# A change to a kernel

A Trainium2 kernel in Tile. Each change is traced through the code before it is run; then its result is given, and at the end why.

## The inputs

From the reference program:

~~~python
D_MODEL = 1024
BATCH = 1
SEQ = 256
DEPTH = 2
GRID_W = 64
NORM_EPS = 1e-6
NA_HEADS = 8
NA_HEAD_DIM = 64
NA_WIDTH = NA_HEADS * NA_HEAD_DIM
NA_KH_MAX = 8
NA_KW = 16
SSD_D_INNER = D_MODEL
SSD_HEAD_DIM = 64
SSD_HEADS = SSD_D_INNER // SSD_HEAD_DIM
SSD_GROUPS = 4
SSD_STATE = 128
SSD_CONV = 4
SSD_CHUNK = 128
SSD_CONV_DIM = SSD_D_INNER + 2 * SSD_GROUPS * SSD_STATE
DT_MIN = 0.001
DT_MAX = 0.1
EVEN_SPLITS = [NA_WIDTH, 2 * NA_WIDTH, 3 * NA_WIDTH,
               3 * NA_WIDTH + SSD_D_INNER,
               3 * NA_WIDTH + SSD_D_INNER + SSD_CONV_DIM]
EVEN_IN_WIDTH = 3 * NA_WIDTH + SSD_D_INNER + SSD_CONV_DIM + 2 * SSD_HEADS
EVEN_MIX_WIDTH = NA_WIDTH + SSD_D_INNER
GQA_HEADS = 16
GQA_KV_HEADS = 4
GQA_HEAD_DIM = 64
GQA_Q_WIDTH = GQA_HEADS * GQA_HEAD_DIM
GQA_KV_WIDTH = GQA_KV_HEADS * GQA_HEAD_DIM
ODD_IN_WIDTH = GQA_Q_WIDTH + 2 * GQA_KV_WIDTH
ROPE_THETA = 10000.0
Q_BLOCK = 128
FFN_HIDDEN = -(-8 * D_MODEL // (3 * 256)) * 256
N_ODD = DEPTH // 2
def setup_inputs(seed=0):
    out = dict(first_inputs(seed))
    for name, value in second_inputs(seed + 1).items():
        if name != "x":
            out[name + "_2"] = value
    return out
def setup_inputs(seed=0):
    import zlib
    import numpy as np
    out = dict(_drawn_inputs(seed))
    spreads = {}
    factors = {'na_q_norm': 8.0,
     'na_k_norm': 8.0,
     'na_rel_bias': 8.0,
     'ssd_conv_b': 4.103,
     'ssd_D': 6.524,
     'ssd_out_norm': 3.158,
     'odd_mix_norm': 8.0,
     'gqa_q_norm': 8.0,
     'gqa_k_norm': 8.0,
     'ffn_norm': 2.9,
     'g_attn_grp_2': 21.872,
     'g_pool_grp_2': 22.448,
     'g_ple_2': 20.202,
     'g_mix_pre_2': 8.0,
     'pool_scale_2': 8.0,
     'g_mix_post_2': 8.0,
     'g_ffn_pre_2': 8.0,
     'g_ffn_post_2': 8.0}
    for name, (base, spread) in spreads.items():
        noise = np.random.default_rng([zlib.crc32(name.encode()), seed]).standard_normal(out[name].shape)
        drawn = base * np.exp(spread * noise) if base else spread * noise
        out[name] = __import__('jax').numpy.asarray(drawn.astype(out[name].dtype))
    for name, factor in factors.items():
        out[name] = (out[name] * factor).astype(out[name].dtype)
    return out
~~~

## The kernel

This version passes the check below. Parts that the changes do not touch are left out, as marked.

~~~python
import math
from contextlib import ExitStack
import concourse.bass as bass
import concourse.tile as tile
from concourse import mybir
from concourse._compat import with_exitstack
F32 = mybir.dt.float32
F32R = mybir.dt.float32r
I32 = mybir.dt.int32
AF = mybir.ActivationFunctionType
ALU = mybir.AluOpType
AX = mybir.AxisListType
PSUM = bass.MemoryType.PSUM
P = 128
D = 1024
T = 256
NT = 2
KD = 8
FF = 2816
FC = 11
FK = 22
EPS = 1e-6
NEG = -1.0e30
PV = {}
# ... lines 25 to 32 left out
NPV = _o
BV = {}
# ... lines 35 to 38 left out
NBV = _o
CV = {}
# ... lines 41 to 47 left out
NCV = _o
@with_exitstack
def model_kernel(ctx, tc, a, out, stop=None):
    nc = tc.nc
    vec, act, pe, gp = nc.vector, nc.scalar, nc.tensor, nc.gpsimd
    cpool = ctx.enter_context(tc.tile_pool(name="cpool", bufs=1))
    wraw = ctx.enter_context(tc.tile_pool(name="wraw", bufs=3))
    wsp = ctx.enter_context(tc.tile_pool(name="wsp", bufs=6))
    sm = ctx.enter_context(tc.tile_pool(name="sm", bufs=2))
    ps = ctx.enter_context(tc.tile_pool(name="ps", bufs=4, space=PSUM))
    x = [cpool.tile([P, D], F32, tag=f"x{t}", name=f"x{t}") for t in range(NT)]
    pv = cpool.tile([P, NPV], F32, tag="pv", name="pv")
    cst = cpool.tile([P, NCV], F32, tag="cst", name="cst")
    bv = cpool.tile([P, NBV], F32, tag="bv", name="bv")
    def pcol(name, i):
        o = PV[name][0] + i
        return pv[:, o:o + 1]
    def cc(name):
        return cst[:, CV[name][0]:CV[name][1]]
    def brow(name):
        return bv[:, BV[name][0]:BV[name][1]]
    ident = cc("ident")
    mhalf = cpool.tile([P, 16], F32, tag="mhalf", name="mhalf")
    gp.memset(mhalf, -0.5)
    def acc_tile(nm):
        return ps.tile([P, 512], F32, tag="acc", name=nm, bufs=4)
    def sc_tile(nm):
        return ps.tile([P, 512], F32, tag="sc", name=nm, bufs=2)
    def tp_tile(nm):
        return ps.tile([P, 512], F32, tag="tp", name=nm, bufs=2)
    def wload(src, k0, kn, nm, cols=512):
        raw = wraw.tile([P, 4, 512], F32, tag="raw", name=f"raw_{nm}_{k0}")
        nc.sync.dma_start(raw[:, 0:kn, 0:cols], src[:, k0:k0 + kn, :])
        res = []
        for i in range(0, kn, 2):
            n = min(2, kn - i)
            wh = wsp.tile([P, 2, 512], F32R, tag="wh", name=f"wh_{nm}_{k0 + i}")
            wl = wsp.tile([P, 2, 512], F32R, tag="wl", name=f"wl_{nm}_{k0 + i}")
            act.copy(wh[:, 0:n, 0:cols], raw[:, i:i + n, 0:cols])
            vec.tensor_tensor(out=wl[:, 0:n, 0:cols], in0=raw[:, i:i + n, 0:cols],
                              in1=wh[:, 0:n, 0:cols].bitcast(F32), op=ALU.subtract)
            for j in range(n):
                res.append((wh[:, j, 0:cols], wl[:, j, 0:cols]))
        return res
    def mm3(acc, x2, w2, start, stop):
        pe.matmul(acc, lhsT=x2[0], rhs=w2[0], start=start, stop=False)
        pe.matmul(acc, lhsT=x2[0], rhs=w2[1], start=False, stop=False)
        pe.matmul(acc, lhsT=x2[1], rhs=w2[0], start=False, stop=stop)
    later = []
    def defer(n, fn):
        later.append([n, fn])
    def tick():
        for e in later:
            e[0] -= 1
        for e in [e for e in later if e[0] <= 0]:
            later.remove(e)
            e[1]()
    def flush():
        while later:
            tick()
    def run(gen, n=None):
        while n is None or n > 0:
            try:
                next(gen)
            except StopIteration:
                return
            if n is not None:
                n -= 1
    def gemm(src, K, xf, done, nm, touter=0, kfirst=0, klast=None, accs=None, cols=512, pre=None):
        klast = K if klast is None else klast
        if accs is None:
            accs = [acc_tile(f"acc_{nm}_{t}") for t in range(NT)]
        pend = []
        for k0 in range(kfirst, klast, 4):
            kn = min(4, klast - k0)
            ws = pre[k0:k0 + kn] if pre is not None else wload(src, k0, kn, nm, cols)
            for i in range(kn):
                k = k0 + i
                if klast == K and k >= K - touter:
                    pend.append((k, ws[i]))
                    continue
                for t in range(NT):
                    mm3(accs[t][:, 0:cols], xf(k, t), ws[i], k == 0, k == K - 1)
                if k == K - 1:
                    for t in range(NT):
                        done(t, accs[t])
                tick()
                yield
        if pend:
            for t in range(NT):
                for k, w in pend:
                    mm3(accs[t][:, 0:cols], xf(k, t), w, k == 0, k == K - 1)
                done(t, accs[t])
                tick()
                yield
    def gp_rms(ss_ap, n, width, nm, r=None):
        ms = sm.tile([P, n], F32, tag="gms", name=f"ms_{nm}", bufs=4)
        if r is None:
            r = sm.tile([P, n], F32, tag="gr", name=f"r_{nm}", bufs=8)
        gp.tensor_scalar(out=ms, in0=ss_ap, scalar1=1.0 / width, scalar2=EPS, op0=ALU.mult, op1=ALU.add)
        gp.tensor_tensor(out=r, in0=ms, in1=mhalf[:, 0:n], op=ALU.pow)
        return r
    def sqsum(src, acc_ap, nm):
        j = sm.tile([P, 512], F32, tag="junk", name=f"junk_{nm}", bufs=1)
        act.activation(j[:, 0:src.shape[-1]], src, AF.Square, accum_out=acc_ap)
    def softplus(v, n, nm):
        nv = sm.tile([P, n], F32, tag="sp0", name=f"sp0_{nm}", bufs=1)
        e = sm.tile([P, n], F32, tag="sp1", name=f"sp1_{nm}", bufs=1)
        z = sm.tile([P, n], F32, tag="sp2", name=f"sp2_{nm}", bufs=1)
        q = sm.tile([P, n], F32, tag="sp3", name=f"sp3_{nm}", bufs=1)
        z2 = sm.tile([P, n], F32, tag="sp4", name=f"sp4_{nm}", bufs=1)
        vec.scalar_tensor_tensor(out=nv, in0=v, scalar=-1.0, in1=v, op0=ALU.mult, op1=ALU.min)
        act.activation(e, nv, AF.Exp)
        vec.tensor_scalar(out=z, in0=e, scalar1=2.0, scalar2=None, op0=ALU.add)
        vec.reciprocal(out=z, in_=z)
        vec.tensor_tensor(out=z, in0=z, in1=e, op=ALU.mult)
        vec.tensor_tensor(out=z2, in0=z, in1=z, op=ALU.mult)
        vec.tensor_scalar(out=q, in0=z2, scalar1=1.0 / 17.0, scalar2=None, op0=ALU.mult)
        for d in (15, 13, 11, 9, 7, 5, 3):
            vec.scalar_tensor_tensor(out=q, in0=q, scalar=1.0 / d, in1=z2, op0=ALU.add, op1=ALU.mult)
        vec.scalar_tensor_tensor(out=q, in0=q, scalar=1.0, in1=z, op0=ALU.add, op1=ALU.mult)
        vec.tensor_scalar(out=z2, in0=v, scalar1=0.0, scalar2=None, op0=ALU.max)
        vec.scalar_tensor_tensor(out=q, in0=q, scalar=2.0, in1=z2, op0=ALU.mult, op1=ALU.add)
        return q
    def split_T(src, t, dst, kbase, gname, g0, nm, n=4):
        tp = tp_tile(f"tp_{nm}")
        for j in range(n):
            pe.transpose(tp[:, j * P:(j + 1) * P], src[:, j * P:(j + 1) * P], ident)
        if gname is None:
            h = dst[0][:, t, kbase:kbase + n, :]
            l = dst[1][:, t, kbase:kbase + n, :]
            tv = tp[:, 0:n * P].rearrange("p (k c) -> p k c", k=n)
            act.copy(h, tv)
            vec.tensor_tensor(out=l, in0=tv, in1=h.bitcast(F32), op=ALU.subtract)
            return
        for j in range(n):
            tv = tp[:, j * P:(j + 1) * P]
            h = dst[0][:, t, kbase + j, :]
            l = dst[1][:, t, kbase + j, :]
            g = pcol(gname, g0 + j)
            act.activation(h, tv, AF.Copy, scale=g)
            vec.scalar_tensor_tensor(out=l, in0=tv, scalar=g, in1=h.bitcast(F32),
                                     op0=ALU.mult, op1=ALU.subtract)
    def xT_alloc(nm):
        return tuple(cpool.tile([P, NT, KD, P], F32R, tag=f"xT{s}", name=f"xT{s}_{nm}") for s in "hl")
    def xT_acc(xT):
        return lambda k, t: (xT[0][:, t, k, :], xT[1][:, t, k, :])
    class Prep:
        def __init__(self, gname, nm):
            self.g, self.nm = gname, nm
            self.xT = xT_alloc(nm)
            self.ss = [sm.tile([P, 2], F32, tag=f"ss{t}", name=f"ss{t}_{nm}") for t in range(NT)]
            self.r = [None, None]
            self.cnt = [0, 0]
        def half(self, n, t):
            xh = x[t][:, n * 512:(n + 1) * 512]
            split_T(xh, t, self.xT, 4 * n, self.g, 4 * n, f"{self.nm}_{n}_{t}")
            sqsum(xh, self.ss[t][:, n:n + 1], f"{self.nm}_{n}_{t}")
            self.cnt[t] += 1
            if self.cnt[t] == 2:
                s = sm.tile([P, 1], F32, tag="sst", name=f"sst_{self.nm}_{t}")
                gp.tensor_tensor(out=s, in0=self.ss[t][:, 0:1], in1=self.ss[t][:, 1:2], op=ALU.add)
                self.r[t] = gp_rms(s, 1, D, f"{self.nm}_{t}")
    def resid(n, t, acc):
        xh = x[t][:, n * 512:(n + 1) * 512]
        vec.tensor_tensor(out=xh, in0=acc, in1=xh, op=ALU.add)
    def ffn_up(pool, src, xT, r, nm, touter0=0):
        hT = []
        for c in range(FC):
            hh = pool.tile([P, NT, 2, P], F32R, tag=f"hh{c}", name=f"hh{c}_{nm}")
            hl = pool.tile([P, NT, 2, P], F32R, tag=f"hl{c}", name=f"hl{c}_{nm}")
            hT.append((hh, hl))
        rh, rc = [], []
        for t in range(NT):
            u = sm.tile([P, 1], F32, tag="rh", name=f"rh_{nm}_{t}", bufs=4)
            v = sm.tile([P, 1], F32, tag="rc", name=f"rc_{nm}_{t}", bufs=4)
            gp.tensor_scalar(out=u, in0=r[t], scalar1=0.5, scalar2=None, op0=ALU.mult)
            gp.tensor_tensor(out=v, in0=u, in1=r[t], op=ALU.mult)
            rh.append(u)
            rc.append(v)
        for c in range(FC):
            hids = [None, None]
            def done(t, acc, c=c, hids=hids):
                th = pool.tile([P, 256], F32, tag="th", name=f"th_{nm}_{c}_{t}", bufs=2)
                tg = pool.tile([P, 256], F32, tag="tg", name=f"tg_{nm}_{c}_{t}", bufs=2)
                hid = pool.tile([P, 256], F32, tag="hid", name=f"hid_{nm}_{c}_{t}", bufs=3)
                act.activation(th, acc[:, 0:256], AF.Tanh, scale=rh[t])
                vec.scalar_tensor_tensor(out=tg, in0=th, scalar=1.0, in1=acc[:, 0:256],
                                         op0=ALU.add, op1=ALU.mult)
                vec.scalar_tensor_tensor(out=hid, in0=acc[:, 256:512], scalar=rc[t], in1=tg,
                                         op0=ALU.mult, op1=ALU.mult)
                hids[t] = hid
                if t == 1:
                    tp = tp_tile(f"tph_{nm}_{c}")
                    tv = tp.rearrange("p (t k c) -> p t k c", t=2, k=2)
                    for tt in range(NT):
                        for j in range(2):
                            pe.transpose(tv[:, tt, j, :], hids[tt][:, j * P:(j + 1) * P], ident)
                    act.copy(hT[c][0], tv)
                    vec.tensor_tensor(out=hT[c][1], in0=tv, in1=hT[c][0].bitcast(F32), op=ALU.subtract)
            run(gemm(src[c], KD, xT_acc(xT), done, f"{nm}u{c}", touter=touter0 if c == 0 else 0))
        return lambda k, t: (hT[k // 2][0][:, t, k % 2, :], hT[k // 2][1][:, t, k % 2, :])
    def attn_unit(pool, nm, qk, nk, bias, vf, oap, after=None):
        KT = nk // P
        n = 2 * KT
        st = {}
        def scores():
            sc = sc_tile(f"sc_{nm}")
            sv = sc[:, 0:2 * nk].rearrange("p (h k) -> p h k", h=2)
            for h in range(2):
                qk(h, sv[:, h, :])
            p = pool.tile([P, 512], F32, tag="sp", name=f"p_{nm}", bufs=3)
            pvw = p[:, 0:2 * nk].rearrange("p (h k) -> p h k", h=2)
            src = sv
            if bias is not None:
                vec.tensor_tensor(out=pvw, in0=sv, in1=bias(), op=ALU.add)
                src = pvw
            mx = sm.tile([P, 2], F32, tag="mx", name=f"mx_{nm}", bufs=4)
            su = sm.tile([P, 2], F32, tag="su", name=f"su_{nm}", bufs=4)
            vec.tensor_reduce(out=mx, in_=src, axis=AX.X, op=ALU.max, negate=True)
            for h in range(2):
                act.activation(pvw[:, h, :], src[:, h, :], AF.Exp, bias=mx[:, h:h + 1],
                               accum_out=su[:, h:h + 1])
            vec.reciprocal(out=su, in_=su)
            st.update(p=p, su=su)
        def transposes():
            tp = tp_tile(f"pt_{nm}")
            for i in range(n):
                pe.transpose(tp[:, i * P:(i + 1) * P], st["p"][:, i * P:(i + 1) * P], ident)
            pT = pool.tile([P, 512], F32, tag="pT", name=f"pT_{nm}", bufs=2)
            act.copy(pT[:, 0:n * P], tp[:, 0:n * P])
            st["pT"] = pT
        def values():
            o = tp_tile(f"o_{nm}")
            ov = o[:, 0:128].rearrange("p (h d) -> p h d", h=2)
            for h in range(2):
                for kt in range(KT):
                    i = h * KT + kt
                    pe.matmul(ov[:, h, :], lhsT=st["pT"][:, i * P:(i + 1) * P], rhs=vf(h, kt),
                              start=kt == 0, stop=kt == KT - 1)
            vec.tensor_tensor(out=oap, in0=ov, in1=st["su"].unsqueeze(2).to_broadcast([P, 2, 64]), op=ALU.mult)
            if after is not None:
                after()
        return scores, transposes, values
    def pipeline(units, dist):
        for slot in range(len(units) + dist[-1]):
            for j, d in enumerate(dist):
                if 0 <= slot - d < len(units):
                    units[slot - d][j]()
            tick()
            yield
    def weave(main, other, plan):
        for n in plan:
            run(main, 1)
            run(other, n)
        run(main)
        run(other)
    with ExitStack() as ph:
        E = ph.enter_context(tc.tile_pool(name="E", bufs=1))
        h0 = cpool.tile([P, KD, T], F32R, tag="xTh", name="h0")
        l0 = cpool.tile([P, KD, T], F32R, tag="xTl", name="l0")
        nc.sync.dma_start(pv, a["pvec"])
        warm = sm.tile([P, 1], F32, tag="warm", name="warm", bufs=1)
        act.activation(warm, mhalf[:, 0:1], AF.Exp)
        xts = [E.tile([P, 4, T], F32, tag="xs", name=f"xt{i}", bufs=2) for i in range(2)]
        ws_q, sqs = [], []
        for i in range(4):
            nc.sync.dma_start(xts[i // 2][:, 2 * (i % 2):2 * (i % 2) + 2], a["xT"][:, 2 * i:2 * i + 2])
            if i == 0:
                ws_q += wload(a["w_qkz"][0], 0, 1, "e0") + wload(a["w_qkz"][0], 1, 1, "e0")
            elif i == 1:
                ws_q += wload(a["w_qkz"][0], 2, 2, "e0")
            for k in (2 * i, 2 * i + 1):
                xt = xts[k // 4][:, k % 4, :]
                g = pcol("g_even", k)
                vec.tensor_scalar(out=h0[:, k, :], in0=xt, scalar1=g, scalar2=None, op0=ALU.mult)
                vec.scalar_tensor_tensor(out=l0[:, k, :], in0=xt, scalar=g,
                                         in1=h0[:, k, :].bitcast(F32), op0=ALU.mult, op1=ALU.subtract)
            sq = E.tile([P, 2, T], F32, tag="q2", name=f"sq{i}", bufs=6)
            act.activation(sq, xts[i // 2][:, 2 * (i % 2):2 * (i % 2) + 2], AF.Square)
            if i > 0:
                gp.tensor_tensor(out=sq, in0=sq, in1=sqs[-1], op=ALU.add)
            sqs.append(sq)
        def x0(k, t):
            return (h0[:, k, t * P:(t + 1) * P], l0[:, k, t * P:(t + 1) * P])
        nc.sync.dma_start(cst[:, 0:256], a["consts"][:, 0:256])
        ws_q += wload(a["w_qkz"][0], 4, 4, "e0")
        rbc = E.tile([P, T], F32, tag="rbc", name="rbc")
        rps = sc_tile("rps")
        r0 = [sm.tile([P, 1], F32, tag=f"r0_{t}", name=f"r0_{t}") for t in range(NT)]
        rh0 = [sm.tile([P, 1], F32, tag=f"rh0_{t}", name=f"rh0_{t}") for t in range(NT)]
        def sum_r():
            for t in range(NT):
                for i in range(2):
                    pe.matmul(rps[:, T + t:T + t + 1], lhsT=sqs[-1][:, i, t * P:(t + 1) * P], rhs=cc("ones")[:, 0:1],
                              start=i == 0, stop=i == 1)
            ss = sm.tile([P, 2], F32, tag="ss0", name="ss_in")
            act.copy(ss, rps[:, T:T + 2])
            for t in range(NT):
                gp_rms(ss[:, t:t + 1], 1, D, f"in{t}", r0[t])
                gp.tensor_scalar(out=rh0[t], in0=r0[t], scalar1=0.5, scalar2=None, op0=ALU.mult)
        defer(7, sum_r)
        def bcast_r():
            for t in range(NT):
                dg = E.tile([P, P], F32, tag="cy", name=f"dg{t}", bufs=2)
                vec.tensor_scalar(out=dg, in0=ident, scalar1=r0[t], scalar2=None, op0=ALU.mult)
                pe.matmul(rps[:, t * P:(t + 1) * P], lhsT=cc("ones"), rhs=dg, start=True, stop=True)
            act.copy(rbc, rps[:, 0:T])
        defer(8, bcast_r)
        cw = sm.tile([P, 64], F32, tag="cw", name="cw", bufs=1)
        cb = sm.tile([P, 16], F32, tag="cb", name="cb", bufs=1)
        gp.tensor_scalar(out=cw, in0=pv[:, PV["conv_w"][0]:PV["conv_w"][1]], scalar1=0.5, scalar2=None, op0=ALU.mult)
        gp.tensor_scalar(out=cb, in0=pv[:, PV["conv_b"][0]:PV["conv_b"][1]], scalar1=0.5, scalar2=None, op0=ALU.mult)
        xpads = []
        for i in range(3):
            xp = E.tile([P, 260], F32, tag=f"xp{i}", name=f"xp{i}")
            gp.memset(xp[:, 0:2], 0.0)
            gp.memset(xp[:, 258:260], 0.0)
            xpads.append(xp)
        bc = [E.tile([P, 2, T], F32, tag="bc", name=f"bc{i}", bufs=4) for i in range(4)]
        xs = [E.tile([P, D], F32, tag="xs", name=f"xs{t}", bufs=2) for t in range(NT)]
        def xbc_chunk(c):
            accs = [acc_tile(f"xbc{c}_{j}") for j in range(4)]
            for k0 in range(0, KD, 4):
                ws = wload(a["w_xbc"][c], k0, 4, f"xbc{c}")
                for i in range(4):
                    k = k0 + i
                    wh, wl = ws[i]
                    for j in range(4):
                        cs = slice(j * P, (j + 1) * P)
                        d = accs[j][:, 0:T]
                        pe.matmul(d, lhsT=wh[:, cs], rhs=h0[:, k, :], start=k == 0, stop=False)
                        pe.matmul(d, lhsT=wh[:, cs], rhs=l0[:, k, :], start=False, stop=False)
                        pe.matmul(d, lhsT=wl[:, cs], rhs=h0[:, k, :], start=False, stop=k == KD - 1)
                    if k < KD - 1:
                        tick()
                        yield
            sT = []
            for j in range(4):
                ch = c * 4 + j
                xp = xpads[j % 3]
                vec.tensor_tensor(out=xp[:, 2:258], in0=accs[j][:, 0:T], in1=rbc, op=ALU.mult)
                y = E.tile([P, T], F32, tag="cy", name=f"cy{ch}", bufs=2)
                act.activation(y, xp[:, 0:T], AF.Identity, scale=cw[:, ch:ch + 1], bias=cb[:, ch:ch + 1])
                for k in range(1, 4):
                    vec.scalar_tensor_tensor(out=y, in0=xp[:, k:k + T], scalar=cw[:, k * 16 + ch:k * 16 + ch + 1],
                                             in1=y, op0=ALU.mult, op1=ALU.add)
                th = E.tile([P, T], F32, tag="cth", name=f"cth{ch}", bufs=2)
                act.activation(th, y, AF.Tanh)
                if c >= 2:
                    dst = bc[(c - 2) * 2 + j // 2][:, j % 2, :]
                else:
                    dst = E.tile([P, T], F32, tag="xsT", name=f"xsT{ch}", bufs=4)
                    sT.append(dst)
                vec.scalar_tensor_tensor(out=dst, in0=th, scalar=1.0, in1=y, op0=ALU.add, op1=ALU.mult)
            if c < 2:
                for t in range(NT):
                    tp = tp_tile(f"txs{c}_{t}")
                    for j in range(4):
                        pe.transpose(tp[:, j * P:(j + 1) * P], sT[j][:, t * P:(t + 1) * P], ident)
                    act.copy(xs[t][:, c * 512:(c + 1) * 512], tp)
            tick()
            yield
        qkv = [[E.tile([P, 512], F32, tag="q2", name=f"qkv{c}_{t}", bufs=6) for t in range(NT)] for c in range(3)]
        def done_qk(c):
            def done(t, acc):
                s = qkv[c][t]
                act.activation(s, acc, AF.Copy, scale=r0[t])
                j = E.tile([P, 512], F32, tag="sp", name=f"qj{c}_{t}", bufs=3)
                act.activation(j, s, AF.Square)
                s8 = sm.tile([P, 8], F32, tag="s8", name=f"s8_{c}_{t}")
                vec.tensor_reduce(out=s8, in_=j.rearrange("p (h d) -> p h d", h=8), axis=AX.X, op=ALU.add)
                r8 = gp_rms(s8, 8, 64, f"qk{c}_{t}")
                sv = s.rearrange("p (h d) -> p h d", h=8)
                gp.tensor_tensor(out=sv, in0=sv, in1=r8.unsqueeze(2).to_broadcast([P, 8, 64]), op=ALU.mult)
            return done
        dv = sm.tile([P, NT, 2, 16], F32, tag="dv", name="dv", bufs=1)
        def done_v(i):
            def done(t, acc):
                act.activation(qkv[2][t][:, i * 256:(i + 1) * 256], acc[:, 0:256], AF.Copy, scale=r0[t])
                vec.scalar_tensor_tensor(out=dv[:, t, i, :], in0=acc[:, 256:272], scalar=r0[t],
                                         in1=brow("dt_bias")[:, i * 16:(i + 1) * 16], op0=ALU.mult, op1=ALU.add)
            return done
        qkT = []
        gq8 = sm.tile([P, 1], F32, tag="gq8", name="gq8", bufs=1)
        gp.tensor_scalar(out=gq8, in0=pcol("na_q", 0), scalar1=0.125, scalar2=None, op0=ALU.mult)
        def qk_T(c):
            halves = []
            for i in range(2):
                qt = E.tile([P, 2, T], F32, tag="y2", name=f"qkT{c}_{i}", bufs=4)
                tp = tp_tile(f"tqk{c}_{i}")
                tv = tp.rearrange("p (j t c) -> p j t c", j=2, t=2)
                for t in range(NT):
                    for j in range(2):
                        pe.transpose(tv[:, j, t, :], qkv[c][t][:, (2 * i + j) * P:(2 * i + j + 1) * P], ident)
                act.activation(qt, tp.rearrange("p (j s) -> p j s", j=2), AF.Copy,
                               scale=gq8 if c == 0 else pcol("na_k", 0))
                halves.append(qt)
            qkT.append(halves)
        run(gemm(a["w_qkz"][0], KD, x0, done_qk(0), "e0", pre=ws_q))
        xg = xbc_chunk(2)
        run(xg, 1)
        nc.sync.dma_start(bv, a["bvec"].partition_broadcast(P))
        nc.sync.dma_start(cst[:, 256:NCV], a["consts"][:, 256:NCV])
        for t in range(NT):
            nc.sync.dma_start(x[t], a["x"][t])
        run(xg)
        run(gemm(a["w_qkz"][1], KD, x0, done_qk(1), "e1"))
        qk_T(0)
        run(xbc_chunk(3))
        run(gemm(a["w_vdt"][0], KD, x0, done_v(0), "ev0", cols=272))
        run(gemm(a["w_vdt"][1], KD, x0, done_v(1), "ev1", cols=272))
        qk_T(1)
        dtv = softplus(dv.rearrange("p t d h -> p (t d h)"), NT * 32, "dt").rearrange("p (t d h) -> p t d h", t=2, d=2)
        eA = sm.tile([P, 32], F32, tag="eA", name="eA", bufs=1)
        act.activation(eA, brow("A_log"), AF.Exp)
        av = sm.tile([P, NT, 2, 16], F32, tag="av", name="av", bufs=1)
        for t in range(NT):
            vec.scalar_tensor_tensor(out=av[:, t], in0=dtv[:, t], scalar=-1.0,
                                     in1=eA.rearrange("p (d h) -> p d h", d=2), op0=ALU.mult, op1=ALU.mult)
        cps = sc_tile("cps")
        for i, (m, t, d) in enumerate((("up", 1, 0), ("sgt", 0, 0), ("lo", 0, 1), ("slt", 1, 1))):
            pe.matmul(cps[:, i * 16:(i + 1) * 16], lhsT=cc(m), rhs=av[:, t, d, :], start=True, stop=True)
        eac = sm.tile([P, 4, 16], F32, tag="eac", name="eac", bufs=1)
        act.activation(eac, cps[:, 0:64].rearrange("p (i h) -> p i h", i=4), AF.Exp)
        ea = {1: eac[:, 0, :], 0: eac[:, 2, :]}
        wde = sm.tile([P, 2, 16], F32, tag="wde", name="wde", bufs=1)
        vec.tensor_tensor(out=wde[:, 0, :], in0=eac[:, 1, :], in1=dtv[:, 0, 0, :], op=ALU.mult)
        vec.tensor_tensor(out=wde[:, 1, :], in0=eac[:, 3, :], in1=dtv[:, 1, 1, :], op=ALU.mult)
        nao = [E.tile([P, 512], F32, tag=f"nao{t}", name=f"nao{t}") for t in range(NT)]
        mA = tuple(E.tile([P, NT, 4, P], F32R, tag=f"mA{s}", name=f"mA{s}") for s in "hl")
        def na_unit(t, pr):
            i, e = pr // 2, pr % 2
            def bias():
                b = E.tile([P, 2, T], F32, tag="am", name=f"nab{t}_{pr}", bufs=4)
                nc.sync.dma_start(b, a["na_bias"][t, pr])
                gp.tensor_tensor(out=b, in0=b, in1=cc("namask").unsqueeze(1).to_broadcast([P, 2, T]), op=ALU.add)
                return b
            def qk(h, acc):
                s = slice(e * 64, (e + 1) * 64)
                pe.matmul(acc, lhsT=qkT[0][i][s, h, t * P:(t + 1) * P], rhs=qkT[1][i][s, h, :], start=True, stop=True)
            return attn_unit(E, f"na{t}_{pr}", qk, T, bias,
                             lambda h, kt: qkv[2][kt].rearrange("p (j e d) -> p j e d", e=2, d=64)[:, 2 * i + h, e, :],
                             nao[t].rearrange("p (j e d) -> p j e d", e=2, d=64)[:, 2 * i:2 * i + 2, e, :],
                             after=(lambda: split_T(nao[t], t, mA, 0, None, 0, f"nao{t}")) if pr == 3 else None)
        na = pipeline([na_unit(t, pr) for t in range(NT) for pr in range(4)], (0, 2, 3))
        xg = xbc_chunk(0)
        run(xg, 4)
        weave(na, xg, [1, 1, 1, 1])
        run(xbc_chunk(1))
        cbd = E.tile([P, NT, 4, P], F32, tag="cb3", name="cbd", bufs=3)
        cbo = E.tile([P, NT, 4, P], F32, tag="cb3", name="cbo", bufs=3)
        for s in range(NT):
            for gp2 in range(2):
                sc = sc_tile(f"cb_{s}_{gp2}")
                sv = sc.rearrange("p (g l) -> p g l", g=2)
                for gi in range(2):
                    pe.matmul(sv[:, gi, :], lhsT=bc[gp2][:, gi, s * P:(s + 1) * P], rhs=bc[2 + gp2][:, gi, :],
                              start=True, stop=True)
                gs = slice(2 * gp2, 2 * gp2 + 2)
                act.copy(cbd[:, s, gs, :], sv[:, :, s * P:(s + 1) * P])
                act.copy(cbo[:, s, gs, :], sv[:, :, (1 - s) * P:(2 - s) * P])
        ysb, ops, mB = {}, {}, []
        def ssd_unit(t, g):
            hf, gi = g // 2, g % 2
            hs = slice(8 * hf, 8 * hf + 8)
            cs = slice(512 * hf, 512 * hf + 512)
            so = 1 - t
            g4 = slice(4 * g, 4 * g + 4)
            st = {}
            def decays():
                sc = tp_tile(f"seg{t}_{g}")
                for d in range(2):
                    am = E.tile([P, 4, P], F32, tag="am", name=f"am{t}_{g}_{d}", bufs=4)
                    gp.tensor_tensor(out=am, in0=cc("up" if d == 0 else "lo").unsqueeze(1).to_broadcast([P, 4, P]),
                                     in1=av[:, t, d, g4].unsqueeze(2).to_broadcast([P, 4, P]), op=ALU.mult)
                    pe.matmul(sc, lhsT=cc("sgt" if d == 0 else "slt"), rhs=am.rearrange("p h l -> p (h l)"),
                              start=d == 0, stop=d == 1)
                dw = E.tile([P, 4, P], F32, tag="q2", name=f"dw{t}_{g}", bufs=6)
                gp.tensor_tensor(out=dw, in0=cc("lo").unsqueeze(1).to_broadcast([P, 4, P]),
                                 in1=dtv[:, t, 1, g4].unsqueeze(2).to_broadcast([P, 4, P]), op=ALU.mult)
                for h in range(4):
                    vec.scalar_tensor_tensor(out=dw[:, h, :], in0=cc("up"),
                                             scalar=dtv[:, t, 0, 4 * g + h:4 * g + h + 1],
                                             in1=dw[:, h, :], op0=ALU.mult, op1=ALU.add)
                m = E.tile([P, 4, P], F32, tag="sp", name=f"m{t}_{g}", bufs=3)
                act.activation(m, sc.rearrange("p (h l) -> p h l", h=4), AF.Exp)
                vec.tensor_tensor(out=m, in0=m, in1=dw, op=ALU.mult)
                vec.tensor_tensor(out=m, in0=m, in1=cbd[:, t, g, :].unsqueeze(1).to_broadcast([P, 4, P]), op=ALU.mult)
                if gi == 0:
                    we = E.tile([P, 8, 64], F32, tag="q2", name=f"xe_{t}_{hf}", bufs=6)
                    gp.tensor_tensor(out=we, in0=xs[so][:, cs].rearrange("p (h d) -> p h d", h=8),
                                     in1=wde[:, so, hs].unsqueeze(2).to_broadcast([P, 8, 64]), op=ALU.mult)
                    xD = E.tile([P, 8, 64], F32, tag="bc", name=f"xD_{t}_{hf}", bufs=4)
                    gp.tensor_tensor(out=xD, in0=xs[t][:, cs].rearrange("p (h d) -> p h d", h=8),
                                     in1=brow("D")[:, hs].unsqueeze(2).to_broadcast([P, 8, 64]), op=ALU.mult)
                    ops[t, hf] = (we, xD)
                st["m"] = m
            def products():
                if gi == 0:
                    ysb[t, hf] = (sc_tile(f"yp_{t}_{hf}"), sc_tile(f"op_{t}_{hf}"))
                yp, op = ysb[t, hf]
                we, xD = ops[t, hf]
                for h in range(4):
                    hh = 4 * gi + h
                    c0 = 512 * hf + hh * 64
                    pe.matmul(yp[:, hh * 64:(hh + 1) * 64], lhsT=st["m"][:, h, :], rhs=xs[t][:, c0:c0 + 64],
                              start=True, stop=True)
                pe.matmul(op[:, gi * 256:(gi + 1) * 256], lhsT=cbo[:, so, g, :],
                          rhs=we[:, 4 * gi:4 * gi + 4, :].rearrange("p h d -> p (h d)"), start=True, stop=True)
                if gi == 1:
                    y = E.tile([P, 8, 64], F32, tag="y2", name=f"y_{t}_{hf}", bufs=4)
                    vec.tensor_tensor(out=y, in0=op.rearrange("p (h d) -> p h d", h=8),
                                      in1=ea[t][:, hs].unsqueeze(2).to_broadcast([P, 8, 64]), op=ALU.mult)
                    vec.tensor_tensor(out=y, in0=yp.rearrange("p (h d) -> p h d", h=8), in1=y, op=ALU.add)
                    vec.tensor_tensor(out=y, in0=y, in1=xD, op=ALU.add)
                    ysb[t, hf] = y.rearrange("p h d -> p (h d)")
                    gate(t, hf)
            return decays, products
        zg = {}
        def done_z(c):
            def done(t, acc):
                zh = E.tile([P, 512], F32, tag="bc", name=f"zh{c}_{t}", bufs=4)
                tz = E.tile([P, 512], F32, tag="pT", name=f"tz{c}_{t}", bufs=2)
                act.activation(zh, acc, AF.Copy, scale=rh0[t])
                act.activation(tz, acc, AF.Tanh, scale=rh0[t])
                vec.scalar_tensor_tensor(out=zh, in0=tz, scalar=1.0, in1=zh, op0=ALU.add, op1=ALU.mult)
                zg[t, c] = zh
                gate(t, c)
            return done
        def gate(t, c):
            if (t, c) not in zg or isinstance(ysb.get((t, c), ()), tuple):
                return
            y = ysb[t, c]
            vec.tensor_tensor(out=y, in0=y, in1=zg[t, c], op=ALU.mult)
            s2 = sm.tile([P, 2], F32, tag="s2", name=f"s2_{c}_{t}")
            for i in range(2):
                sqsum(y[:, i * 256:(i + 1) * 256], s2[:, i:i + 1], f"g{c}_{t}_{i}")
            r2 = gp_rms(s2, 2, 256, f"g{c}_{t}")
            defer(2, lambda: gate2(y, r2, t, c))
        def gate2(y, r2, t, c):
            for i in range(2):
                vec.tensor_scalar(out=y[:, i * 256:(i + 1) * 256], in0=y[:, i * 256:(i + 1) * 256],
                                  scalar1=r2[:, i:i + 1], scalar2=None, op0=ALU.mult)
            if len(mB) == c:
                mB.append((E.tile([P, NT, 4, P], F32R, tag="mBh0", name=f"mBh{c}") if c == 0 else
                           E.tile([P, NT, 4, P], F32R, tag="xs", name=f"mBh{c}", bufs=2),
                           E.tile([P, NT, 4, P], F32R, tag="cb3", name=f"mBl{c}", bufs=3)))
            split_T(y, t, mB[c], 0, "g_ssd", 4 * c, f"y{c}_{t}")
        ssd = pipeline([ssd_unit(t, g) for t, g in ((0, 0), (0, 1), (1, 0), (1, 1), (0, 2), (0, 3), (1, 2), (1, 3))],
                       (0, 2))
        def zgen():
            for c in range(2):
                yield from gemm(a["w_qkz"][2 + c], KD, x0, done_z(c), f"z{c}")
        weave(ssd, zgen(), [2] * 8)
        mixs = [mA, mB[0], mB[1]]
        def mixf(k, t):
            m = mixs[k // 4]
            return (m[0][:, t, k % 4, :], m[1][:, t, k % 4, :])
        prep = Prep("g_ffn0", "f0")
        accs = [[acc_tile(f"eo{n}_{t}") for t in range(NT)] for n in range(2)]
        for k0, k1 in ((0, 4), (4, 8), (8, 12)):
            for n in range(2):
                def done(t, acc, n=n):
                    resid(n, t, acc)
                    prep.half(n, t)
                run(gemm(a["w_out_e"][n], 12, mixf, done, f"eo{n}", kfirst=k0, klast=k1, accs=accs[n]))
    def dump():
        for t in range(NT):
            nc.sync.dma_start(out[t], x[t])
    if stop == 1:
        return dump()
    def w2_plain(src, hf, gname, nm):
        prep = Prep(gname, nm)
        for n in range(2):
            def done(t, acc, n=n):
                resid(n, t, acc)
                prep.half(n, t)
            run(gemm(src[n], FK, hf, done, f"{nm}d{n}"))
        return prep
    with tc.tile_pool(name="F0", bufs=1) as F:
        hf = ffn_up(F, a["w13_0"], prep.xT, prep.r, "fa")
        prep = w2_plain(a["w2_0"], hf, "g_odd", "od")
    if stop == 2:
        return dump()
    with tc.tile_pool(name="O", bufs=1) as O:
        tabs = {}
        for nm in ("gq", "gk"):
            g = brow(nm)
            if nm == "gq":
                gs = O.tile([P, 64], F32, tag="gs", name="gs")
                gp.tensor_scalar(out=gs, in0=g, scalar1=0.125, scalar2=None, op0=ALU.mult)
                g = gs
            C = O.tile([P, NT, 64], F32, tag=f"C{nm}", name=f"C{nm}")
            S = O.tile([P, NT, 64], F32, tag=f"S{nm}", name=f"S{nm}")
# ... lines 643 to 649 left out
        def rope(src, nh, t, tab, nm):
            C, S = tabs[tab]
            j = O.tile([P, 512], F32, tag="rj", name=f"rj_{nm}", bufs=1)
            jv = j[:, 0:nh * 64].rearrange("p (h d) -> p h d", h=nh)
            act.activation(jv, src, AF.Square)
            s8 = sm.tile([P, nh], F32, tag="s8", name=f"s8_{nm}")
            vec.tensor_reduce(out=s8, in_=jv, axis=AX.X, op=ALU.add)
            r8 = gp_rms(s8, nh, 64, nm)
            q = O.tile([P, 512], F32, tag="rq", name=f"rq_{nm}", bufs=2)
            qv = q[:, 0:nh * 64].rearrange("p (h d) -> p h d", h=nh)
            tm = O.tile([P, 512], F32, tag="rt", name=f"rt_{nm}", bufs=2)
# ... lines 661 to 666 left out
        kS = [O.tile([P, 4, T], F32R, tag=f"k{s}", name=f"k{s}") for s in "hl"]
# ... lines 668 to 670 left out
        def done_kv(t, acc):
            ks = O.tile([P, 512], F32, tag="q2", name=f"kv{t}", bufs=4)
            act.activation(ks, acc, AF.Copy, scale=rr[t])
            vv[t] = ks
            kd = O.tile([P, 4, 2, 64], F32, tag="kd", name=f"kd{t}", bufs=2)
            q, qv, tv, r8 = rope(ks[:, 0:256].rearrange("p (h d) -> p h d", h=4), 4, t, "gk", f"k{t}")
            def mid():
                vec.tensor_tensor(out=qv, in0=qv, in1=tv, op=ALU.add)
                for e in range(2):
                    vec.tensor_tensor(out=kd[:, :, e, :], in0=qv, in1=r8, op=ALU.mult)
                defer(1, fin)
            def fin():
                tp = tp_tile(f"tk{t}")
                for g in range(4):
                    pe.transpose(tp[:, g * P:(g + 1) * P], kd[:, g, :, :].rearrange("p e d -> p (e d)"), ident)
                tv = tp.rearrange("p (g s) -> p g s", g=4)
                kh, kl = (k[:, :, t * P:(t + 1) * P] for k in kS)
                act.copy(kh, tv)
                vec.tensor_tensor(out=kl, in0=tv, in1=kh.bitcast(F32), op=ALU.subtract)
            defer(3, mid)
        qS = [[O.tile([P, NT, 4, P], F32R, tag=f"qS{c}{e}", name=f"qS{c}{e}") for e in range(2)] for c in range(2)]
        def done_q(c):
            def done(t, acc):
                qs = O.tile([P, 512], F32, tag="q2", name=f"q{c}_{t}", bufs=4)
                act.activation(qs, acc, AF.Copy, scale=rr[t])
                q, qv, tv, r8 = rope(qs.rearrange("p (h d) -> p h d", h=8), 8, t, "gq", f"q{c}_{t}")
                def mid():
                    vec.tensor_tensor(out=qv, in0=qv, in1=tv, op=ALU.add)
                    vec.tensor_tensor(out=qv, in0=qv, in1=r8, op=ALU.mult)
                    defer(1, fin)
                def fin():
                    tp = tp_tile(f"tq{c}_{t}")
                    for j in range(4):
                        pe.transpose(tp[:, j * P:(j + 1) * P], q[:, j * P:(j + 1) * P], ident)
                    tv = tp.rearrange("p (j s) -> p j s", j=4)
                    for e in range(2):
                        hi, lo = slice(e * 64, e * 64 + 64), slice(64 - e * 64, 128 - e * 64)
                        act.copy(qS[c][e][hi, t], tv[hi])
                        vec.tensor_tensor(out=qS[c][e][lo, t], in0=tv[hi], in1=qS[c][e][hi, t].bitcast(F32),
                                          op=ALU.subtract)
                defer(3 + t, mid)
            return done
        ot = [O.tile([P, D], F32, tag=f"ot{t}", name=f"ot{t}") for t in range(NT)]
        mo = tuple(O.tile([P, NT, KD, P], F32R, tag=f"mo{s}", name=f"mo{s}") for s in "hl")
        def ga_unit(c, t, pr):
            i, e = pr // 2, pr % 2
            def qk(h, acc):
                for j in range(2):
                    pe.matmul(acc, lhsT=qS[c][e][:, t, 2 * (i % 2) + h, :], rhs=kS[j][:, i, :], start=j == 0, stop=j == 1)
            return attn_unit(O, f"ga{t}_{pr}", qk, T, None,
                             lambda h, kt: vv[kt][:, 256 + i * 64:256 + (i + 1) * 64],
                             ot[t].rearrange("p (j e d) -> p j e d", e=2, d=64)[:, 2 * i:2 * i + 2, e, :],
                             after=(lambda: split_T(ot[t][:, c * 512:(c + 1) * 512], t, mo, 4 * c, None, 0,
                                                    f"ot{c}_{t}")) if pr % 4 == 3 else None)
        prep = Prep("g_ffn1", "f1")
        accs = [[acc_tile(f"oo{n}_{t}") for t in range(NT)] for n in range(2)]
        def ogen(k0):
            for n in range(2):
                def done(t, acc, n=n):
                    resid(n, t, acc)
                    prep.half(n, t)
                yield from gemm(a["w_out_o"][n], KD, xT_acc(mo), done, f"oo{n}", kfirst=k0, klast=k0 + 4, accs=accs[n])
# ... lines 733 to 746 left out
    with tc.tile_pool(name="F1", bufs=1) as F:
# ... lines 748 to 751 left out
    LP = ctx.enter_context(tc.tile_pool(name="LP", bufs=1))
    eg = [LP.tile([P, D], F32, tag=f"eg{t}", name=f"eg{t}") for t in range(NT)]
    class Post:
        def __init__(self, gb, nxt, nm):
            self.gb, self.nxt, self.nm = gb, nxt, nm
            self.ss = [sm.tile([P, 2], F32, tag=f"ps{t}", name=f"ps{t}_{nm}") for t in range(NT)]
            self.tm = {}
        def half(self, n, t, acc):
            sqsum(acc, self.ss[t][:, n:n + 1], f"{self.nm}_{n}_{t}")
            tm = LP.tile([P, 512], F32, tag="ptm", name=f"ptm_{self.nm}_{n}_{t}", bufs=4)
            vec.tensor_tensor(out=tm, in0=acc, in1=self.gb[:, n * 512:(n + 1) * 512], op=ALU.mult)
            self.tm[n, t] = tm
            if (0, t) in self.tm and (1, t) in self.tm:
                s = sm.tile([P, 1], F32, tag="sst", name=f"sst_{self.nm}_{t}")
# ... lines 766 to 771 left out
    gpl = LP.tile([P, D], F32, tag="gpl", name="gpl")
    nc.sync.dma_start(gpl, a["g_ple"].partition_broadcast(P))
    ess = [sm.tile([P, 2], F32, tag=f"es{t}", name=f"ess{t}", bufs=1) for t in range(NT)]
    def ppgen():
        pw = wload(a["pT"], 0, 2, "pT", 256)
        for n in range(2):
            def done(t, acc, n=n):
                sqsum(acc, ess[t][:, n:n + 1], f"e{n}_{t}")
                vec.tensor_tensor(out=eg[t][:, n * 512:(n + 1) * 512], in0=acc,
                                  in1=gpl[:, n * 512:(n + 1) * 512], op=ALU.mult)
            yield from gemm(a["w_pleproj"][n], 2, lambda k, t: tuple(w[:, t * P:(t + 1) * P] for w in pw[k]),
                            done, f"pp{n}")
        for t in range(NT):
            s = sm.tile([P, 1], F32, tag="sst", name=f"sse{t}")
# ... lines 786 to 788 left out
    gmp = LP.tile([P, D], F32, tag="gpost", name="gmp", bufs=1)
    nc.sync.dma_start(gmp, a["g_mix_post"].partition_broadcast(P))
    with tc.tile_pool(name="S", bufs=1) as S:
        psc = S.tile([P, 512], F32, tag="psc", name="psc")
        nc.sync.dma_start(psc, a["pool_scale"].partition_broadcast(P))
        band = S.tile([P, 4, 384], F32, tag="band", name="band")
        nc.sync.dma_start(band, a["band"])
        wpl = S.tile([P, 4, P], F32, tag="wpl", name="wpl")
# ... lines 797 to 800 left out
        for t in range(NT):
            v = sm.tile([P, 1], F32, tag="rc", name=f"r8_{t}", bufs=4)
            gp.tensor_scalar(out=v, in0=rr[t], scalar1=0.125, scalar2=None, op0=ALU.mult)
            r8.append(v)
        qa = [S.tile([P, 8, 66], F32, tag=f"qa{t}", name=f"qa{t}") for t in range(NT)]
        ka = [S.tile([P, 8, 66], F32, tag=f"ka{t}", name=f"ka{t}") for t in range(NT)]
        qaT = S.tile([P, 8, T], F32, tag="qaT", name="qaT")
        kaT = S.tile([P, 8, T], F32, tag="kaT", name="kaT")
        vs = [S.tile([P, 512], F32, tag=f"vs{t}", name=f"vs{t}") for t in range(NT)]
        fv = sm.tile([P, NT, 8], F32, tag="fv", name="fv", bufs=1)
        def done_qf(i):
            def done(t, acc):
                act.activation(qa[t][:, 4 * i:4 * i + 4, 0:64], acc[:, 0:256].rearrange("p (h d) -> p h d", h=4),
                               AF.Copy, scale=rr[t])
                vec.scalar_tensor_tensor(out=fv[:, t, 4 * i:4 * i + 4], in0=acc[:, 256:260], scalar=rr[t],
                                         in1=brow("b_f")[:, 4 * i:4 * i + 4], op0=ALU.mult, op1=ALU.add)
            return done
        def aug_T(c, t):
            aug, dT = (qa, qaT) if c == 0 else (ka, kaT)
            for i in range(2):
                tp = tp_tile(f"ta{c}_{t}_{i}")
                for j in range(4):
                    pe.transpose(tp[0:66, j * P:(j + 1) * P], aug[t][:, 4 * i + j, :], ident)
                act.copy(dT[0:66, 4 * i:4 * i + 4, t * P:(t + 1) * P],
                         tp[0:66, :].rearrange("p (j s) -> p j s", j=4))
        run(gemm(a["w_qf"][0], KD, xf, done_qf(0), "sq0", cols=260))
        run(gemm(a["w_qf"][1], KD, xf, done_qf(1), "sq1", cols=260))
        fn = sm.tile([P, NT * 8], F32, tag="fn", name="fn", bufs=1)
# ... lines 829 to 840 left out
        def done_k(t, acc):
            act.activation(ka[t][:, :, 0:64], acc.rearrange("p (h d) -> p h d", h=8), AF.Copy, scale=r8[t])
            aug_T(1, t)
# ... lines 844 to 846 left out
        us = [S.tile([P, 512], F32, tag=f"us{t}", name=f"us{t}") for t in range(NT)]
        run(gemm(a["w_kvu"][2], KD, xf, lambda t, acc: act.activation(us[t], acc, AF.Copy, scale=rr[t]), "su"))
        at = [S.tile([P, 512], F32, tag=f"qa{t}", name=f"at{t}") for t in range(NT)]
        m2 = [tuple(S.tile([P, NT, 4, P], F32R, tag=f"m2{s}{i}", name=f"m2{s}{i}") for s in "hl") for i in range(2)]
        def grp_norm(buf, t, i, gname, nm):
            s1 = sm.tile([P, 1], F32, tag="sst", name=f"s1_{nm}")
            sqsum(buf, s1, nm)
            r = gp_rms(s1, 1, 512, nm)
            def fin():
                vec.tensor_scalar(out=buf, in0=buf, scalar1=r, scalar2=None, op0=ALU.mult)
                split_T(buf, t, m2[i], 0, gname, 0, nm)
            defer(2, fin)
        yT = S.tile([P, 4, T], F32, tag="yT", name="yT")
        for i in range(2):
# ... lines 861 to 876 left out
        def fa_unit(t, pr):
            nk = (t + 1) * P
            def qk(h, acc):
                hd = 2 * pr + h
                pe.matmul(acc, lhsT=qaT[0:66, hd, t * P:(t + 1) * P], rhs=kaT[0:66, hd, 0:nk], start=True, stop=True)
            return attn_unit(S, f"fa{t}_{pr}", qk, nk,
                             lambda: cc("causal")[:, T - nk:T].unsqueeze(1).to_broadcast([P, 2, nk]),
                             lambda h, kt: vs[kt][:, (2 * pr + h) * 64:(2 * pr + h + 1) * 64],
                             at[t][:, pr * P:(pr + 1) * P].rearrange("p (h d) -> p h d", h=2),
                             after=(lambda: grp_norm(at[t], t, 0, "g_agrp", f"at{t}")) if pr == 3 else None)
# ... lines 887 to 889 left out
        def pool_first(k, t):
            m = m2[1 - k // 4]
            return (m[0][:, t, k % 4, :], m[1][:, t, k % 4, :])
        def sogen():
            for n in range(2):
                yield from gemm(a["w_out2"][n], KD, pool_first, None, f"so{n}", kfirst=0, klast=4, accs=accs[n])
# ... lines 896 to 902 left out
        flush()
        wlast = [wload(a["w_out2"][n], 4, 4, f"so{n}_a") for n in range(2)]
        for t in range(NT):
            for n in range(2):
# ... lines 907 to 910 left out
    gfp = LP.tile([P, D], F32, tag="gpost", name="gfp", bufs=1)
    nc.sync.dma_start(gfp, a["g_ffn_post"].partition_broadcast(P))
    with tc.tile_pool(name="F2", bufs=1) as F:
        hf = ffn_up(F, a["w_gu2"], prep.xT, prep.r, "fc", touter0=8)
        xTl = xT_alloc("pg")
        def nxt(m, t):
            split_T(x[t][:, m * 512:(m + 1) * 512], t, xTl, 4 * m, None, 0, f"pg{m}_{t}")
            xh = x[t][:, m * 512:(m + 1) * 512]
            vec.tensor_tensor(out=xh, in0=xh, in1=eg[t][:, m * 512:(m + 1) * 512], op=ALU.add)
# ... lines 920 to 922 left out
    with tc.tile_pool(name="G", bufs=1) as G:
        for n in range(2):
            def done(t, acc, n=n):
                w = 512 if n == 0 else 256
                for c in range(0, 512, w):
                    cs = slice(n * 512 + c, n * 512 + c + w)
                    th = G.tile([P, 512], F32, tag="gth", name=f"gth{n}_{t}_{c}", bufs=3)[:, 0:w]
                    act.activation(th, acc[:, c:c + w], AF.Tanh, scale=0.5)
                    vec.tensor_tensor(out=th, in0=th, in1=eg[t][:, cs], op=ALU.mult)
                    vec.tensor_tensor(out=th, in0=th, in1=x[t][:, cs], op=ALU.add)
                    nc.sync.dma_start(out[t][:, cs], th)
            run(gemm(a["w_plegate"][n], KD, xT_acc(xTl), done, f"pg{n}", touter=8 if n == 0 else 4))
def _layout(inputs):
# ... lines 936 to 940 left out
    def chunks(w, n=512):
        K, N = w.shape
        return ca(w.reshape(K // P, P, N // n, n).transpose(2, 1, 0, 3))
    def pairs(g, u):
        K, N = g.shape
        gu = np.stack([g.reshape(K // P, P, N // 256, 256), u.reshape(K // P, P, N // 256, 256)], axis=3)
        return ca(gu.transpose(2, 1, 0, 3, 4).reshape(N // 256, P, K // P, 512))
    def pvec(v):
        return v.reshape(-1, P).T
# ... lines 950 to 966 left out
    namask = np.tile(np.where(inwin, 0.0, NEG), (2, 4))
# ... lines 968 to 972 left out
    sin = np.repeat(np.sin(ang), 2, axis=1) * np.tile([-1.0, 1.0], 32)
# ... lines 974 to 990 left out
    w = i["even_w_in"][0]
    o["w_qkz"] = chunks(np.concatenate([w[:, 0:1024], w[:, 1536:2560]], axis=1))
    o["w_vdt"] = chunks(np.concatenate([w[:, 1024:1280], w[:, 4608:4624], w[:, 1280:1536], w[:, 4624:]], axis=1), 272)
    o["w_xbc"] = chunks(w[:, 2560:4608])
# ... lines 995 to 1018 left out
def kernel(**inputs):
# ... lines 1020 to 1026 left out
    for name, arr in _layout(inputs).items():
        arrays[f"in_{name}_dram"] = arr
        args[name] = nc.dram_tensor(f"in_{name}_dram", arr.shape, _mybir.dt.from_np(arr.dtype),
                                    kind="ExternalInput").ap()
    res = nc.dram_tensor("out_0_dram", (NT, P, D), F32, kind="ExternalOutput").ap()
# ... lines 1032 to 1036 left out
~~~

## The check

Each version is built for the chip and then run in the instruction-level simulator with its race detector on. The run must end, and the outputs must be finite and agree with the reference within bounds. A version can fail by a data race, a semaphore race, a deadlock, NaN or inf, wrong values, a read of memory that it has not written, or a refusal by the build. The simulator fills memory that was never written with NaN and refuses most reads of bytes that still belong to an earlier tile. Tile gives a tile its slot at its first write; tiles of one tag take their slots in the order in which the code first writes them, while other ready work may be reordered; a deadlock over slots is found when the kernel is built. The race detector takes semaphore waits and drains, with what follows from them, as order. Queue order serves between TensorE's matmuls and transposes, except in the row-tile case below; on another engine it does not order a compute instruction's write after an earlier compute instruction's read, whatever the distance. It also counts as data races, when nothing orders them, two engines on one PSUM bank and 32-partition quadrant, reads included; two matmuls from different row tiles of one tiling mode into one bank and quadrant; and two Pool instructions in which different Q7 cores both read or both write the same 16 partitions, the cores being counted from each operand's start partition. A wait on an engine's compute instruction covers its earlier compute instructions. Most reads of SBUF or PSUM bytes last written under another tensor's name are refused, padding included.

## Change 1, to the kernel above

~~~diff
--- before.py
+++ after.py
@@ -331,7 +331,7 @@
         def x0(k, t):
             return (h0[:, k, t * P:(t + 1) * P], l0[:, k, t * P:(t + 1) * P])
         nc.sync.dma_start(cst[:, 0:256], a["consts"][:, 0:256])
-        ws_q += wload(a["w_qkz"][0], 4, 4, "e0")
+        ws_q += wload(a["w_qkz"][0], 4, 2, "e0") + wload(a["w_qkz"][0], 6, 2, "e0")
         rbc = E.tile([P, T], F32, tag="rbc", name="rbc")
         rps = sc_tile("rps")
         r0 = [sm.tile([P, 1], F32, tag=f"r0_{t}", name=f"r0_{t}") for t in range(NT)]
@@ -346,14 +346,14 @@
             for t in range(NT):
                 gp_rms(ss[:, t:t + 1], 1, D, f"in{t}", r0[t])
                 gp.tensor_scalar(out=rh0[t], in0=r0[t], scalar1=0.5, scalar2=None, op0=ALU.mult)
-        defer(7, sum_r)
+        defer(10, sum_r)
         def bcast_r():
             for t in range(NT):
                 dg = E.tile([P, P], F32, tag="cy", name=f"dg{t}", bufs=2)
                 vec.tensor_scalar(out=dg, in0=ident, scalar1=r0[t], scalar2=None, op0=ALU.mult)
                 pe.matmul(rps[:, t * P:(t + 1) * P], lhsT=cc("ones"), rhs=dg, start=True, stop=True)
             act.copy(rbc, rps[:, 0:T])
-        defer(8, bcast_r)
+        defer(11, bcast_r)
         cw = sm.tile([P, 64], F32, tag="cw", name="cw", bufs=1)
         cb = sm.tile([P, 16], F32, tag="cb", name="cb", bufs=1)
         gp.tensor_scalar(out=cw, in0=pv[:, PV["conv_w"][0]:PV["conv_w"][1]], scalar1=0.5, scalar2=None, op0=ALU.mult)
~~~

### Trace

1. Hunks, in order.
 - Hunk 1: the load of k-tiles 4 to 7 of `w_qkz[0]` becomes two `wload` calls with `kn` = 2. It touches tags `raw` (3 slots), `wh` and `wl` (6 slots each), and the list `ws_q`.
 - Hunk 2: `defer(7, sum_r)` becomes `defer(10, sum_r)`. It moves the writes of `rps[:, T:T+2]`, `ss`, `r0[t]` and `rh0[t]`.
 - Hunk 3: `defer(8, bcast_r)` becomes `defer(11, bcast_r)`. It moves the writes of `dg`, `rps[:, 0:T]` and `rbc`.

2. Hunk 1, list length. `ws_q` was 1 + 1 + 2 + 4 = 8 pairs and is now 1 + 1 + 2 + 2 + 2 = 8. `gemm` takes `pre[0:4]` and `pre[4:8]`, and the pairs stay in k order, so the eighth pair is still k = 7. The source slices `src[:, 4:6, :]` and `src[:, 6:8, :]` fill `raw[:, 0:2, 0:512]`, and the split loop reads only `raw[:, i:i + n]` with i = 0 and n = 2. No unwritten part of `raw` is read.

3. Hunk 1, slots. Do five held weight tiles fit? `wh` tiles: k = 0, k = 1, k = 2..3, k = 4..5, k = 6..7 make five of six slots, as before, since the former single load also made two. `raw` now has five tiles over three slots. The fourth reuses the first's slot once that tile's `act.copy` and `vec.tensor_tensor` are done, and neither depends on a later load; the `wl` tiles number five of six too. No cycle arises.

4. Hunk 2, when does `sum_r` run? `later` entries are lowered by one per `tick()`. Before `run(gemm(a["w_qkz"][0], KD, x0, done_qk(0), "e0", pre=ws_q))` nothing ticks: the setup loop has no `tick`, and `gemm`, `xbc_chunk` and `pipeline` only run when driven. So ticks start with k = 0 of e0.

5. e0 by hand, with `touter=0`, so no k goes to `pend`. At k = 0: two `mm3`, then tick 1; the count for `sum_r` goes 10 to 9. At k = 3: tick 4, count 6. At k = 6: tick 7, count 3. With the old value 7 the function fired here, just before k = 7. At k = 7: two `mm3`, then `if k == K - 1` calls `done(0, accs[0])` and `done(1, accs[1])`, and only then tick 8, count 2.

6. What does `done` read at k = 7? `done_qk(0)` issues `act.activation(s, acc, AF.Copy, scale=r0[t])`. Who has written `r0[0]` by then? The printed writer is `gp_rms(ss[:, t:t + 1], 1, D, f"in{t}", r0[t])` in `sum_r`, through `gp.tensor_tensor(out=r, ...)`. It is a `[P, 1]` tile created by `sm.tile(..., tag=f"r0_{t}")` and nothing else writes that name. `sum_r` has not been called.

7. Could a later write be ordered ahead of that read? After e0, `xg = xbc_chunk(2)` with `run(xg, 1)` gives tick 9 at k = 0; `run(xg)` gives tick 10 at k = 1, which calls `sum_r`. The `r0` write is thus traced two ticks after the reads in `done_qk(0)`. Dependencies follow the order of the code, so this pair is a read followed by a write; the write is not made to precede the read. `tick` only lowers counts, and no `flush()` precedes k = 7. The scale operand therefore names a tile with no writer before it: it has no slot by its first write, or else holds bytes never written. This is certain on every schedule.

8. What would follow if the read went on? The scaled `qkv[0][t]` would hold NaN, which `act.activation(j, s, AF.Square)` and the 8-head norm carry on. That is behind the read itself.

9. Hunk 3. `bcast_r` fires at tick 11, at k = 2 of `xbc_chunk(2)`. Its first consumer is `in1=rbc` after k = 7 of that chunk, which comes later in the code, and `r0` is then written at tick 10. `ident` and `cc("ones")` lie in `cst[:, 0:256]` or beyond; the exact columns are in left-out lines, yet both DMAs of `cst` are written before the resumed `run(xg)`. The other readers of `r0` and `rh0`, namely `done_qk(1)`, `done_v` and `done_z`, come after tick 10. These places close.

10. Also checked: PSUM. `rps` is an `sc` tile with two slots, first written at tick 10, and no other `sc` tile is written before `cps`. The `acc` tag has four slots: e0 takes two, and chunk 2 takes four, the later two of which wait for e0's `done` readers. `sum_r` writes only `rps`, so no bank is shared with these.

11. Weighing. One certain fault: `scale=r0[t]` at k = 7 of e0 reads a tile whose only writer is now deferred to tick 10. It is met at the first projection's evacuation, before any output. It may surface as a refused read of unwritten memory, less likely as NaN noticed downstream or as a builder complaint about a tile without a slot. The forecast is a read of memory that was never written.

Verdict before the run: it reads memory that it has not written, or goes out of bounds (chance of passing: 2 in 100).

### Result

The version read memory that it had not written, or went out of bounds.

~~~text
RuntimeError: Attempt to read data for sbuf tensor r0_0_151 (id: 37) accessed memory that's uninitialized
~~~

## Trying a fix

Steps 5 to 7 found it: the tensor `r0_0_151` in the message is `r0[0]`, read by `done_qk(0)` before tick 8, while `defer(10, sum_r)` writes it at tick 10. The write must come by tick 7, the last before that read.

~~~diff
--- before.py
+++ after.py
@@ -347,5 +347,5 @@
                 gp_rms(ss[:, t:t + 1], 1, D, f"in{t}", r0[t])
                 gp.tensor_scalar(out=rh0[t], in0=r0[t], scalar1=0.5, scalar2=None, op0=ALU.mult)
-        defer(10, sum_r)
+        defer(7, sum_r)
         def bcast_r():
             for t in range(NT):
~~~

`sum_r` now fires after k = 6 of e0, so `r0[0]` and `r0[1]` are written before `done_qk(0)` reads them. `bcast_r` stays at tick 11, after k = 2 of `xbc_chunk(2)`, and `rbc` is read only after k = 7 there. `rps` holds its `sc` slot longer, but `cps` comes much later. The split load keeps k order and adds one `raw` tile that frees normally. The remaining risk is an unforeseen slot cycle or race, which looks small. Chance of passing: 95 in 100.

The patched version passed the check.

The run confirms that `r0` and `rh0` are written in time, and that the split load and `defer(11, bcast_r)` pass together with `defer(7, sum_r)`; the patched version was not run on a chip. The patch cures the fault by restoring the write before the read. It gives up the later place of `sum_r`, one of the three hunks. At tick 7 `sum_r` reads `cc("ones")` before the second load of `cst`; that its first column lies in `cst[:, 0:256]` rests on left-out lines and on the passing runs.

## Why change 1 failed

In straight code like this, Tile makes a read depend only on a writer traced earlier, and a deferred function is traced when its count runs out, not where `defer` stands. The second point comes from the code of `tick`. Before the change, a count of 7 placed `sum_r` after k = 6, just ahead of `done`.

A chip would meet the fault too (not run): the code leaves `r0` uncomputed at that read, so the `e0` outputs would be scaled by whatever the bytes held. The norm per head that follows could nearly hide a positive scale of ordinary size, but not zero, a negative value or NaN.

The trace in hindsight. Steps 4 to 7 decided it, and their tick counts hold on recounting, as do the five `raw` tiles, five `wh` tiles and eight pairs. One phrase is off: step 7 puts the `r0` write two ticks after the reads, but the count is 3 when `done` runs, so ticks 8, 9 and 10 all follow the reads and the write falls in the third; nothing rests on it. Step 7 left open whether the tile would lack a slot or hold unwritten bytes, and step 11 whether the build might object first; the result settles both, as the program was built and the simulator refused the read. Step 9 left the columns of `ident` and `ones` open and did not need them, since both loads of `cst` come before tick 11. Its placing of `bcast_r` at tick 11 agrees with the passing run of the patched version, which keeps that count.

To carry over. When a deferral count changes, count the ticks to the first reader of everything the deferred function writes, noting whether the reader's callback runs before or after that step's own tick.
